# A change to a kernel

A Trainium2 kernel in raw Bass. Each change is traced through the code before it is run; then its result is given, and at the end why.

## The inputs

From the reference program:

~~~python
D_MODEL = 1024
BATCH = 1
SEQ = 512
DEPTH = 2
H_ATTN = 8
D_ATTN = 64
ATTN_QK = H_ATTN * 2 * D_ATTN
ATTN_V = H_ATTN * 2 * D_ATTN
Q_BLOCK = 128
N_BUCKETS = 32
MAX_DISTANCE = 128
H_MLSTM = 4
DK_MLSTM = 128
DV_MLSTM = 256
MLSTM_QK = H_MLSTM * DK_MLSTM
MLSTM_V = H_MLSTM * DV_MLSTM
N_MLSTM_GATES = 4
CONV_WIDTH = 3
MLSTM_CHUNK = 64
D_FF = ((8 * D_MODEL // 3 + 255) // 256) * 256
EPS = 1e-6
SPLIT_SIZES = (ATTN_QK, ATTN_QK, ATTN_V, MLSTM_QK, MLSTM_QK, MLSTM_V, MLSTM_V,
               N_MLSTM_GATES * H_MLSTM, D_MODEL, D_MODEL)
D_IN = 2 * ATTN_QK + ATTN_V + 2 * MLSTM_QK + 2 * MLSTM_V + N_MLSTM_GATES * H_MLSTM + 2 * D_MODEL
kernel_name = 'hybrid_diffattn_mlstm_encoder'
_drawn_inputs = setup_inputs
def setup_inputs(seed: int = 0) -> dict:
    key = jax.random.key(seed)
    ks = jax.random.split(key, 24)
    nrm = jax.random.normal
    D = D_MODEL
    def gain(k, n):
        return 1.0 + 0.05 * nrm(k, (DEPTH, n), jnp.float32)
    ib = 0.1 * nrm(ks[13], (DEPTH, 2, H_MLSTM), jnp.float32)
    fb = jnp.linspace(3.0, 6.0, H_MLSTM, dtype=jnp.float32) + 0.1 * nrm(ks[14], (DEPTH, 2, H_MLSTM), jnp.float32)
    return {
        'x': nrm(ks[0], (BATCH, SEQ, D), jnp.float32),
        'rel_bias': 0.5 * nrm(ks[1], (N_BUCKETS, H_ATTN), jnp.float32),
        'ln_mix_pre': gain(ks[2], D),
        'ln_mix_post': gain(ks[3], D),
        'ln_ffn_pre': gain(ks[4], D),
        'ln_ffn_post': gain(ks[5], D),
        'w_in': nrm(ks[6], (DEPTH, D, D_IN), jnp.float32) * D ** -0.5,
        'lambda_q1': 0.1 * nrm(ks[7], (DEPTH, D_ATTN), jnp.float32),
        'lambda_k1': 0.1 * nrm(ks[8], (DEPTH, D_ATTN), jnp.float32),
        'lambda_q2': 0.1 * nrm(ks[9], (DEPTH, D_ATTN), jnp.float32),
        'lambda_k2': 0.1 * nrm(ks[10], (DEPTH, D_ATTN), jnp.float32),
        'attn_subln': gain(ks[11], 2 * D_ATTN),
        'mlstm_conv': nrm(ks[12], (DEPTH, CONV_WIDTH, 2 * MLSTM_QK), jnp.float32) * CONV_WIDTH ** -0.5,
        'mlstm_gate_bias': jnp.concatenate([ib, fb], axis=1),
        'mlstm_norm': gain(ks[15], MLSTM_V),
        'w_branch_attn': nrm(ks[16], (DEPTH, ATTN_V, D), jnp.float32) * ATTN_V ** -0.5,
        'w_branch_mlstm': nrm(ks[17], (DEPTH, MLSTM_V, D), jnp.float32) * MLSTM_V ** -0.5,
        'w_out': nrm(ks[18], (DEPTH, D, D), jnp.float32) * D ** -0.5,
        'w_gate_up': nrm(ks[19], (DEPTH, D, 2 * D_FF), jnp.float32) * D ** -0.5,
        'w_down': nrm(ks[20], (DEPTH, D_FF, D), jnp.float32) * D_FF ** -0.5,
    }
def setup_inputs(seed=0):
    import zlib
    import numpy as np
    out = dict(_drawn_inputs(seed))
    spreads = {}
    factors = {'lambda_q2': 3.392}
    for name, (base, spread) in spreads.items():
        noise = np.random.default_rng([zlib.crc32(name.encode()), seed]).standard_normal(out[name].shape)
        drawn = base * np.exp(spread * noise) if base else spread * noise
        out[name] = __import__('jax').numpy.asarray(drawn.astype(out[name].dtype))
    for name, factor in factors.items():
        out[name] = (out[name] * factor).astype(out[name].dtype)
    return out
~~~

## The kernel

This version passes the check below. Parts that the changes do not touch are left out, as marked.

~~~python
import math
from contextlib import ExitStack, contextmanager
import concourse.bass as bass
from concourse import mybir
F32 = mybir.dt.float32
F32R = mybir.dt.float32r
ALU = mybir.AluOpType
ACT = mybir.ActivationFunctionType
P = 128
D = 1024
T = 512
KC = D // P
TB = T // P
HA = 8
DA = 64
HM = 4
DK = 128
DV = 256
DFF = 2816
FC = DFF // P
# ... lines 21 to 24 left out
U_GATE = 0
U_ATT = U_GATE + 2
U_MLSTM = U_ATT + 3 * HA
U_MERGE = U_MLSTM + 6 * HM
# ... lines 29 to 34 stand in the diff
C_MIX_PRE, C_MIX_POST, C_FFN_PRE, C_FFN_POST = 0, 8, 16, 24
C_HEAD = 32
C_SUBLN = C_HEAD + 8 * HM
C_BIAS_I, C_BIAS_F = C_SUBLN + 1, C_SUBLN + 2
C_LQ1, C_LQ2, C_LK1, C_LK2 = C_SUBLN + 3, C_SUBLN + 4, C_SUBLN + 5, C_SUBLN + 6
C_LAM_INIT, C_ONE_MINUS = C_SUBLN + 7, C_SUBLN + 8
SMALL = C_SUBLN + 9
TOEP = T + T - P
TOEP_SIZE = (P + 1) * 2 * T
class Count:
    def __init__(self):
        self.base, self.k = 0, 0
    def next(self, n=1):
        self.k += n
        return self.base + self.k
    def now(self):
        return self.base + self.k
@contextmanager
def loop(eng, n, per):
    with eng.Fori(0, n) as i:
        starts = {}
        for c, k in per.items():
            starts[c] = c.base, c.k
            c.base, c.k = c.now() + i * k, 0
        yield i
        assert all(c.k == k for c, k in per.items()), [(c.k, k) for c, k in per.items()]
    for c, k in per.items():
        c.base, c.k = starts[c][0], starts[c][1] + n * k
def hybrid_encoder(nc, depth, x_in, stream, small_in, rel_in, onehot_in, rows_dram, toep_dram, out):
    ctx = ExitStack()
    with ctx:
        sem = lambda name: ctx.enter_context(nc.semaphore(name))
        free = [nc.sbuf_base + (-nc.sbuf_base) % 64]
        def place(name, shape, dt, at=None):
# ... lines 69 to 76 left out
        def new(name, shape, dt=F32):
            return place(name, shape, dt)[0]
        ident = new("ident", [P, P])
        ones = new("ones", [P, T])
# ... lines 81 to 86 left out
        small = new("small", [P, SMALL])
        lam = new("lam", [P, 8])
# ... lines 89 to 93 left out
        h_hi = new("h_hi", [P, KC, T], F32R)
        h_lo = new("h_lo", [P, KC, T], F32R)
        y, _ = place("y", [P, KC, T], F32, h_at)
        sq = [new(f"sq{i}", [P, T]) for i in range(2)]
        hf = [new(f"hf{i}", [P, T]) for i in range(3)]
        rinv = new("rinv", [P, T])
        acc = hf[2]
# ... lines 101 to 117 left out
        at = m_at
# ... lines 119 to 134 left out
        at = work_at
# ... lines 136 to 140 left out
        at = work_at
# ... lines 142 to 149 left out
        qm, at = place("qm", [P, T], F32, at)
        km, at = place("km", [P, T], F32, at)
        vm_t = []
        for i in range(2):
            t_, _ = place(f"vm_t{i}", [P, T], F32, masked_at + i * T * 4)
            vm_t.append(t_)
        vm, at = place("vm", [P, TB, DV + 1], F32, at)
# ... lines 157 to 160 left out
        hm, at = place("hm", [P, TB, DV], F32, at)
        hp, at = place("hp", [P, 8], F32, at)
        hg, at = place("hg", [P, 2, 2, TB], F32, at)
        sel, at = place("sel", [P, 2, P], F32, at)
        dn, at = place("dn", [P, 4, TB], F32, at)
        assert at <= nc.sbuf_usable_end, at
        free[0] = max(free[0], at)
        at = work_at
        g_hi, at = place("g_hi", [P, KC, T], F32R, at)
        g_lo, at = place("g_lo", [P, KC, T], F32R, at)
# ... lines 171 to 176 left out
        f_hi, at = place("f_hi", [P, FC, T], F32R, mix_at)
        f_lo, at = place("f_lo", [P, FC, T], F32R, at)
# ... lines 179 to 182 left out
        pf, at = place("pf", [P, T], F32, at)
        assert at <= nc.sbuf_usable_end, at
        onehot, at = place("onehot", [N_BUCKETS, 2 * T], F32, work_at)
        relt, at = place("relt", [N_BUCKETS, HA], F32, at)
        rows, _ = place("rows", [HA, 2 * T], F32, rows_at)
        pj = [ctx.enter_context(nc.psum_tensor(f"pj{i}", [P, T], F32)) for i in range(2)]
        sc = [ctx.enter_context(nc.psum_tensor(f"sc{i}", [P, T], F32)) for i in range(2)]
        tp = [ctx.enter_context(nc.psum_tensor(f"tp{i}", [P, T], F32)) for i in range(2)]
        oa = ctx.enter_context(nc.psum_tensor("oa", [P, T], F32))
        mi = ctx.enter_context(nc.psum_tensor("mi", [P, T], F32))
# ... lines 193 to 200 left out
        s_mi_free = sem("mi_free")
# ... lines 202 to 207 left out
        s_x = sem("x_chunk_ready")
# ... lines 209 to 215 left out
        s_dve = sem("dve_chain")
        s_pool = sem("pool_chain")
        s_lam_in = sem("lambda_products_ready")
        s_lam_sum = sem("lambda_sums_ready")
        s_lam_exp = sem("lambda_exps_ready")
# ... lines 221 to 263 left out
        s_ff = sem("ffn_chunk_ready")
        s_y = sem("y_ready")
        s_sqy = sem("output_square_ready")
        s_sqacc = sem("output_square_added")
        s_acc = sem("output_squares_ready")
        s_accsum = sem("output_squares_summed")
# ... lines 270 to 274 left out
        def _(sp):
# ... lines 276 to 288 left out
        def _(pool):
# ... lines 290 to 292 left out
            pool.memset(ones[:], 1.0).then_inc(s_const, 1)
# ... lines 294 to 304 left out
            def split(i, s):
# ... lines 306 to 311 left out
                pool.tensor_tensor(w_hi[b][:], raw[s][:], zero[:].to_broadcast([P, D]), ALU.add).then_inc(s_hi, 1)
                pool.wait_ge(s_hi, n * RAW_SLOTS + (s + 1))
                pool.tensor_tensor(w_lo[b][:], raw[s][:], w_hi[b][:].bitcast(F32), ALU.subtract).then_inc(s_split, 1)
# ... lines 315 to 320 left out
        def _(pe):
            pj_use = [Count(), Count()]
            sc_use = [Count(), Count()]
            tp_use = [Count(), Count()]
            oa_use, mi_use = Count(), Count()
# ... lines 326 to 332 stand in the diff
            pe.wait_ge(s_in, 64)
            for i in range(2):
                pe.wait_ge(s_sc_free[i], sc_use[i].next())
                mm = pe.matmul(sc[i][0:HA, :], relt[:], onehot[:, i * T:(i + 1) * T], start=True, stop=True)
                mm.then_inc(s_rel, 1)
            def block_product(bank, b, k, hi, lo, kk, first, last):
                w = slice(k * P, (k + 1) * P)
                pe.matmul(pj[bank][:], w_hi[b][:, w], hi[:, kk, :], start=first, stop=False)
                pe.matmul(pj[bank][:], w_hi[b][:, w], lo[:, kk, :], start=False, stop=False)
                return pe.matmul(pj[bank][:], w_lo[b][:, w], hi[:, kk, :], start=False, stop=last)
            def product(l, u, uoff, bank, hi, lo, blocks, k0=0, first=True, last=True, at_chunk=None, chunk0=0):
                b = u % 2
                pe.wait_ge(s_split, l * UNITS + uoff + (u + 1))
                for k in range(blocks):
                    for work in (at_chunk or {}).get(chunk0 + k, ()):
                        work()
                    mm = block_product(bank, b, k, hi, lo, k0 + k, first and k == 0, last and k == blocks - 1)
                mm.then_inc(s_unit[b], 1)
            def tile(l, u, hi, lo, uoff=0, at_chunk=None, chunk0=0):
                pe.wait_ge(s_pj_free[u % 2], pj_use[u % 2].next())
                product(l, u, uoff, u % 2, hi, lo, KC, at_chunk=at_chunk, chunk0=chunk0)
            def tile_pair(l, u):
                for d in range(2):
                    pe.wait_ge(s_pj_free[d], pj_use[d].next())
                    pe.wait_ge(s_split, l * UNITS + (u + d + 1))
                for k in range(KC):
                    pe.wait_ge(s_h, hn.next())
                    for d in range(2):
                        mm = block_product(d, d, k, h_hi, h_lo, k, k == 0, k == KC - 1)
                        if k == KC - 1:
                            mm.then_inc(s_unit[d], 1)
            def sum_square(k):
                if k == 0:
                    pe.wait_ge(s_mi_free, mi_use.next())
                pe.wait_ge(s_sq, sqn.next())
                pe.matmul(mi[:], ones[:, 0:P], sq[k % 2][:], start=k == 0, stop=k == KC - 1).then_inc(s_squsd, 1)
# ... lines 369 to 375 stand in the diff
            tpi = [0]
            def transpose4(srcs, done):
                b = tpi[0] % 2
                tpi[0] += 1
                pe.wait_ge(s_tp_free[b], tp_use[b].next())
                for j, src in enumerate(srcs):
                    mm = pe.transpose(tp[b][:, j * P:(j + 1) * P], src, ident[:])
                mm.then_inc(done, 1)
            def taken(bank):
                pe.wait_ge(s_pj_free[bank], pj_use[bank].now() + 1)
            def v_transpose(h):
                taken(h % 2)
                transpose4([v_t[:, j * P:(j + 1) * P] for j in range(TB)], s_vtr)
            def scores(p, qb):
                for c in range(2):
                    pe.wait_ge(s_sc_free[c], sc_use[c].next())
                    q = q_hl[p][:, c, qb * P:(qb + 1) * P]
                    pe.matmul(sc[c][:], q, k_hh[p][:, c, :], start=True, stop=False)
                    pe.matmul(sc[c][:], q, k_l0[p][:, c, :], start=False, stop=True).then_inc(s_sc, 1)
            def a_transpose(kb):
                if kb == 0:
                    pe.wait_ge(s_a, an.next(TB))
                transpose4([s_tile[2 * qb][:, kb * P:(kb + 1) * P] for qb in range(TB)], s_atr)
            def values(p, kb):
                if kb == 0:
                    pe.wait_ge(s_vtok, vtokn.next())
                    pe.wait_ge(s_oa_free, oa_use.next())
                pe.wait_ge(s_at, atn.next())
                mm = pe.matmul(oa[:], v_tok[p][:, kb, :], a_t[kb][:], start=kb == 0, stop=kb == TB - 1)
                if kb == TB - 1:
                    mm.then_inc(s_pv, 1)
            def head_sum():
                pe.wait_ge(s_sqa, sqan.next())
                pe.wait_ge(s_mi_free, mi_use.next())
# ... lines 410 to 430 stand in the diff
                         oa_use: 2, mi_use: 2, hparn: 1, qmn: 1, vmtokn: 2, amn: 1, hnn: 1}
            per_layer = {pj_use[0]: 71, pj_use[1]: 71,
# ... lines 433 to 448 stand in the diff
                    pe.wait_ge(s_ready, cnt.next())
                    for j in range(TB):
                        mm = pe.transpose(sc[i][:, j * P:(j + 1) * P], src[:, j * P:(j + 1) * P], ident[:])
                    mm.then_inc(s_gtr, 1)
                step(l, 0, before=False)
                with loop(pe, HA // 2 - 1, per_pair) as i:
                    step(l, 1, i * 2)
                    step(l, 2, i * 2)
                step(l, HA - 1)
                for kb in range(TB):
                    a_transpose(kb)
# ... lines 460 to 468 stand in the diff
                        pe.matmul(bank[:], sel[:, d, :], neg_m[:], start=True, stop=True).then_inc(s_bc, 1)
                    for j in range(2, 4):
                        tile(l, U_MLSTM + j, h_hi, h_lo, h * 6)
                    for e in range(2):
                        pe.wait_ge(s_tp_free[e], tp_use[e].next())
                        taken(e)
                        for j in range(TB):
# ... lines 476 to 478 left out
                    for jb in range(TB):
# ... lines 480 to 482 left out
                    tile(l, U_MLSTM + 4, h_hi, h_lo, h * 6)
                    pe.wait_ge(s_am, amn.next())
                    pe.wait_ge(s_vmtok, vmtokn.next(2))
                    for tb in range(TB):
                        pair = [(oa, s_oa_free, oa_use), (mi, s_mi_free, mi_use)] if tb % 2 == 0 else \
                            [(tp[0], s_tp_free[0], tp_use[0]), (tp[1], s_tp_free[1], tp_use[1])]
                        for d, (bank, s_free, use) in enumerate(pair):
                            pe.wait_ge(s_free, use.next())
                            js = range(tb + 1) if d == 0 else range(tb, TB)
                            for jb in js:
                                mm = pe.matmul(bank[:, 0:DV + 1], d_tile[4 * d + jb][:, tb * P:(tb + 1) * P],
# ... lines 494 to 505 stand in the diff
                    tile(l, U_MERGE + 1, h_hi, h_lo, i * 4)
                    pe.wait_ge(s_mo, mon.now())
                    tile(l, U_MERGE + 2, a_hi, a_lo, i * 4)
                    tile(l, U_MERGE + 3, m_hi, m_lo, i * 4)
                pe.wait_ge(s_mg, mgn.next(8))
                for j in range(KC):
                    tile(l, U_OUT + j, g_hi, g_lo)
                sum_output()
                for k in range(KC):
                    sum_square(k)
                tile_pair(l, U_FFN)
# ... lines 517 to 528 stand in the diff
            chain = Count()
            def link(ins):
                ins.then_inc(s_act, 1)
                act.wait_ge(s_act, chain.next())
            squsd, xn, hfn, lamn, gfmn, vtrn, maxn, atrn, pvn, ssan, rfn = (Count() for _ in range(11))
            sqaccn, accsumn = Count(), Count()
            hparn, bcn, maskn, cvn, vmtrn, hmn, mon, mgn, ffn, yn = (Count() for _ in range(10))
# ... lines 536 to 540 left out
            for i in range(2):
                act.wait_ge(s_rel, i + 1)
                link(act.activation(rows[:, i * T:(i + 1) * T], sc[i][0:HA, :], ACT.Copy))
                act.sem_inc(s_sc_free[i], 1)
            act.sem_inc(s_rows, 1)
            def log_exp_table():
                act.preload_act_table_set("natural_log_exp_and_others")
            def square(src, k):
                if k >= 2:
                    act.wait_ge(s_squsd, squsd.now() + (k - 1))
                act.activation(sq[k % 2][:], src, ACT.Square).then_inc(s_sq, 1)
            def rinv_from_mi(width, ready):
                link(act.activation(rinv[:], mi[:], ACT.Ln, scale=1.0 / width, bias=eps[:]))
                act.sem_inc(s_mi_free, 1)
                act.activation(rinv[:], rinv[:], ACT.Exp, scale=-0.5).then_inc(ready, 1)
            def norm_before():
                for k in range(KC):
                    act.wait_ge(s_x, xn.next())
                    square(x[:, k, :], k)
                act.wait_ge(s_squsd, squsd.next(KC))
                rinv_from_mi(D, s_rinv)
                for k in range(KC):
                    act.wait_ge(s_hf, hfn.next())
                    act.activation(h_hi[:, k, :], hf[k % 3][:], ACT.Copy).then_inc(s_hhi, 1)
            def norm_after():
                log_exp_table()
                for j in range(KC):
                    act.wait_ge(s_y, yn.next())
# ... lines 569 to 575 stand in the diff
                act.wait_ge(s_unit[u % 2], unit(l, u, extra))
                ins = act.activation(dst, pj[u % 2][:], func, scale=scale, bias=bias_ap)
                if done is None:
                    ins.then_inc(s_pj_free[u % 2], 1)
                else:
                    link(ins)
                    act.sem_inc(s_pj_free[u % 2], 1)
                    act.sem_inc(done, 1)
# ... lines 584 to 587 left out
            def from_tp(dst, done, cnt, s_full):
# ... lines 589 to 592 left out
                act.sem_inc(s_tp_free[b], 1)
                act.sem_inc(done, 1)
            lanes = [slice(c * DA, (c + 1) * DA) for c in range(2)]
            def q_high(l, h, extra):
                u = U_ATT + 3 * h
                act.wait_ge(s_unit[u % 2], unit(l, u, extra))
                for c, r in enumerate(lanes):
                    last = act.activation(q_hl[h % 2][r, c, :], pj[u % 2][r, :], ACT.Copy, scale=DA ** -0.5)
                last.then_inc(s_qkhi, 1)
            def k_high(l, h, extra):
                u = U_ATT + 3 * h + 1
                act.wait_ge(s_unit[u % 2], unit(l, u, extra))
                for c, r in enumerate(lanes):
                    for dst in lanes:
                        last = act.activation(k_hh[h % 2][dst, c, :], pj[u % 2][r, :], ACT.Copy)
                last.then_inc(s_qkhi, 1)
            def v_out(l, h, extra):
                evac(l, U_ATT + 3 * h + 2, extra, v_t[:])
            def v_tokens(p):
# ... lines 612 to 632 stand in the diff
                act.wait_ge(s_toep, 16 * HA)
                load_bias(0, 0, 0)
                k_high(l, 0, 0)
                v_out(l, 0, 0)
                def step(h, pairs=0, before=True):
                    p = h % 2
                    def exp(t):
                        act.wait_ge(s_max, maxn.next())
                        act.activation(s_tile[t][:], s_tile[t][:], ACT.Exp, bias=stat[:, 1, t:t + 1],
                                       accum_out=stat[:, 2, t:t + 1]).then_inc(s_exp, 1)
                    if h < HA - 1:
# ... lines 644 to 647 left out
                    if h < HA - 1:
# ... lines 649 to 680 left out
                with loop(act, HM, per_mlstm) as h:
                    for qk in (qm, km):
                        act.wait_ge(s_cv, cvn.next())
                        last = act.activation(qk[:], qk[:], ACT.Silu)
                    last.then_inc(s_qm, 1)
                    log_exp_table()
                    act.wait_ge(s_hpar, hparn.next())
                    for d in range(2):
                        act.wait_ge(s_bc, bcn.next())
                        act.wait_ge(s_mask, maskn.next())
                        for jb in range(TB):
# ... lines 692 to 697 left out
                            last = act.activation(tile_[:, me], masked[d][:, jb, :], ACT.Exp, bias=b)
                        link(last)
                        act.sem_inc(s_tp_free[d], 1)
                        act.sem_inc(s_dexp, 1)
                    evac(l, U_MLSTM + 2, h * 3, vm_t[0][:])
                    evac(l, U_MLSTM + 3, h * 3, vm_t[1][:])
                    for e in range(2):
# ... lines 705 to 707 left out
                        act.sem_inc(s_tp_free[e], 1)
                        act.sem_inc(s_vmtok, 1)
                    evac(l, U_MLSTM + 4, h * 3, sig_o[0][:], func=ACT.Sigmoid)
                    log_exp_table()
                    for tb in range(TB):
                        act.wait_ge(s_hm, hmn.next())
                        last = act.activation(sq[tb // 2][:, tb % 2 * DV:(tb % 2 + 1) * DV], hm[:, tb, :], ACT.Square, accum_out=dn[:, 2, tb:tb + 1])
                    link(last)
                    link(act.activation(dn[:, 2, :], dn[:, 2, :], ACT.Ln, scale=1.0 / DV, bias=eps[:]))
                    act.activation(dn[:, 3, :], dn[:, 2, :], ACT.Exp, scale=-0.5).then_inc(s_rm, 1)
                    evac(l, U_MLSTM + 5, h * 3, sig_o[1][:], s_so, ACT.Sigmoid)
                    act.wait_ge(s_mo, mon.next(2))
                with loop(act, KC, {mgn: 1}) as i:
                    for j, dst in enumerate((sga, sgm)):
                        act.wait_ge(s_unit[j], unit(l, U_MERGE + j, i * 2))
                        act.activation(dst[:], pj[j][:], ACT.Sigmoid).then_inc(s_sg, 1)
# ... lines 724 to 729 stand in the diff
                    act.wait_ge(s_ff, ffn.next())
                norm_after()
            act.wait_ge(s_x, xn.next(KC))
            act.dma_start(out.rearrange("(k p) t -> p k t", p=P), x[:]).then_inc(s_out, 16)
            act.wait_ge(s_out, 16)
        @block.vector
        def _(dve):
            chain = Count()
            def link(ins):
# ... lines 739 to 745 stand in the diff
            def at(t_, i):
                return t_[:, bass.ds(i, 1), :].rearrange("p a t -> p (a t)")
            def norm_before(g):
                dve.wait_ge(s_rinv, rinvn.next())
                def low(k):
                    dve.wait_ge(s_hhi, hhin.next())
                    dve.tensor_tensor(h_lo[:, k, :], hf[k % 3][:], h_hi[:, k, :].bitcast(F32),
                                      ALU.subtract).then_inc(s_h, 1)
                for k in range(KC):
                    if k >= 3:
                        dve.wait_ge(s_h, hn.next())
                    dve.scalar_tensor_tensor(out=hf[k % 3][:], in0=x[:, k, :], scalar=small[:, g + k:g + k + 1],
                                             in1=rinv[:], op0=ALU.mult, op1=ALU.mult).then_inc(s_hf, 1)
# ... lines 759 to 761 left out
                hn.next(3)
            def norm_after(l, last_units, g):
                for j, u in enumerate(last_units):
                    dve.wait_ge(s_unit[u % 2], unit(l, u))
# ... lines 766 to 790 stand in the diff
                                       1.0, None, ALU.mult))
                dve.tensor_tensor(lam[:, 0:2], small[:, C_LQ1:C_LQ1 + 2], small[:, C_LK1:C_LK1 + 2],
# ... lines 793 to 801 stand in the diff
                    dve.wait_ge(s_qkhi, qkhin.next())
                    for c, (r, dst) in enumerate(zip(lanes, lanes[::-1])):
                        last = dve.scalar_tensor_tensor(out=q_hl[h % 2][dst, c, :], in0=pj[h % 2][r, :], scalar=DA ** -0.5,
                                                        in1=q_hl[h % 2][r, c, :].bitcast(F32),
                                                        op0=ALU.mult, op1=ALU.subtract)
                    last.then_inc(s_pj_free[h % 2], 1)
                def k_low(h):
                    dve.wait_ge(s_qkhi, qkhin.next())
                    for c, r in enumerate(lanes):
                        last = dve.tensor_tensor(k_l0[h % 2][r, c, :], pj[1 - h % 2][r, :],
                                                 k_hh[h % 2][r, c, :].bitcast(F32), ALU.subtract)
                    last.then_inc(s_pj_free[1 - h % 2], 1)
                for k_l in k_l0:
                    for c, r in enumerate(lanes[::-1]):
                        dve.memset(k_l[r, c, :].bitcast(F32), 0.0)
                back = (slice(32, 64), slice(None, None, -1))
                dve.wait_ge(s_gif, gifn.next())
                dve.wait_ge(s_gln, gln.next())
                link(dve.scalar_tensor_tensor(out=log_f[:], in0=g_f[:], scalar=0.0, in1=g_abs[:],
                                              op0=ALU.min, op1=ALU.subtract))
                link(dve.tensor_tensor_scan(cum_f[:], ones[:], log_f[:], 0.0, ALU.mult, ALU.add))
                link(dve.tensor_tensor_scan(cum_f[back], ones[32:64, :], log_f[back], 0.0, ALU.mult, ALU.add))
                link(dve.tensor_tensor(g_rel[:], g_i[:], cum_f[:], ALU.subtract))
                q_low(0)
                link(dve.tensor_tensor_scan(m_run[:], g_rel[:], g_rel[:], 0.0, ALU.max, ALU.max))
# ... lines 827 to 832 stand in the diff
                    dve.tensor_copy(dst[:].rearrange("p b n -> p (b n)"), sc[i][:]).then_inc(s_sc_free[i], 1)
                def combine(qb):
                    p0, p1 = s_tile[2 * qb], s_tile[2 * qb + 1]
                    dve.wait_ge(s_exp, expn.next(2))
                    link(dve.reciprocal(stat[:, 3, 2 * qb:2 * qb + 2], stat[:, 2, 2 * qb:2 * qb + 2]))
                    link(dve.tensor_scalar(stat[:, 4, qb:qb + 1], stat[:, 3, 2 * qb + 1:2 * qb + 2], lam[:, 5:6],
                                           None, ALU.mult))
                    link(dve.tensor_scalar(p1[:], p1[:], stat[:, 4, qb:qb + 1], None, ALU.mult))
                    dve.scalar_tensor_tensor(out=p0[:], in0=p0[:], scalar=stat[:, 3, 2 * qb:2 * qb + 1],
                                             in1=p1[:], op0=ALU.mult, op1=ALU.add).then_inc(s_a, 1)
                def head_output(h):
                    dve.wait_ge(s_ra, ran.next())
                    dve.scalar_tensor_tensor(out=at(a_hi, h), in0=oa[:], scalar=lam[:, 6:7], in1=rinv[:],
                                             op0=ALU.mult, op1=ALU.mult)
                    link(dve.scalar_tensor_tensor(out=hf[0][:], in0=oa[:], scalar=lam[:, 6:7], in1=rinv[:],
                                                  op0=ALU.mult, op1=ALU.mult))
                    dve.sem_inc(s_oa_free, 1)
                    link(dve.tensor_tensor(at(a_lo, h), hf[0][:], at(a_hi, h).bitcast(F32), ALU.subtract))
                    dve.sem_inc(s_rinv_free, 1)
                def step(h, passed=0, before=True):
                    b = h % 2
                    dve.wait_ge(s_bias[b], biasn[b].next(16))
                    if before:
                        dve.wait_ge(s_atr, atrn.next(TB))
                    for t in range(8):
                        qb = t // 2
                        dve.wait_ge(s_sc, scn.next())
                        dve.memset(junk[:], 0.0)
                        link(dve.tensor_tensor_reduce(out=s_tile[t][:], in0=sc[t % 2][:],
                                                      in1=bias[b][:, T - P - qb * P:2 * T - P - qb * P],
                                                      scale=1.0, scalar=-3e38, op0=ALU.add, op1=ALU.max,
                                                      accum_out=stat[:, 0, t:t + 1]))
                        dve.sem_inc(s_sc_free[t % 2], 1)
                        dve.tensor_scalar(stat[:, 1, t:t + 1], stat[:, 0, t:t + 1], -1.0, None,
                                          ALU.mult).then_inc(s_max, 1)
                        if t % 2 == 1 and t >= 3:
                            combine(qb - 1)
                        if h < HA - 1 and t in (1, 5):
                            (q_low if t == 1 else k_low)(h + 1)
                    combine(TB - 1)
                    if before:
                        head_output(passed + (h - 1))
                step(0, before=False)
                with loop(dve, HA // 2 - 1, per_pair) as i:
                    step(1, i * 2)
                    step(2, i * 2)
                step(HA - 1)
                head_output(HA - 1)
                with loop(dve, HM, per_mlstm) as h:
                    dve.tensor_scalar(hp[:], small[:, bass.ds(h * 8 + C_HEAD, 8)], 1.0, None, ALU.mult)
                    for g, src in enumerate((gcol, ecol)):
                        for d in range(2):
                            dve.tensor_scalar(hg[:, g, d, :], src[:, :, bass.ds(h + 32 * d, 1)].rearrange("p b a -> p (b a)"),
                                              1.0, None, ALU.mult)
                    dve.memset(vm[:, :, DV:DV + 1], 1.0)
                    for d in range(2):
                        last = dve.tensor_scalar(sel[:, d, :], ident[:, bass.ds(h + 32 * d, 1)].to_broadcast([P, P]),
                                                 1.0, None, ALU.mult)
                    link(last)
                    dve.sem_inc(s_hpar, 1)
                    for j, cv in enumerate((qm, km)):
                        bank = pj[j]
                        dve.wait_ge(s_unit[j], unit(l, U_MLSTM + j, h * 3))
                        link(dve.tensor_scalar(cv[:], bank[:], hp[:, 3 * j + 1:3 * j + 2], None, ALU.mult))
                        link(dve.scalar_tensor_tensor(out=cv[:, 1:T], in0=bank[:, 0:T - 1], scalar=hp[:, 3 * j:3 * j + 1],
                                                      in1=cv[:, 1:T], op0=ALU.mult, op1=ALU.add))
# ... lines 899 to 901 left out
                        dve.sem_inc(s_pj_free[j], 1)
                        dve.sem_inc(s_cv, 1)
                    for d, mask in enumerate((mask_fw, mask_bw)):
                        dve.wait_ge(s_bc, bcn.next())
                        dve.tensor_tensor(masked[d][:], tp[d][:].rearrange("p (b n) -> p b n", b=TB),
                                          mask[:].unsqueeze(1).to_broadcast([P, TB, P]), ALU.add).then_inc(s_mask, 1)
                    dve.wait_ge(s_dexp, dexpn.next(2))
                    for jb in range(TB):
                        dve.wait_ge(s_st, stn.next())
                        for d in range(2):
                            r = slice(jb * P, T) if d == 0 else slice(0, (jb + 1) * P)
                            t_ = d_tile[4 * d + jb]
                            last = dve.scalar_tensor_tensor(out=t_[:, r], in0=sc[jb % 2][:, r], scalar=DK ** -0.5,
                                                            in1=t_[:, r], op0=ALU.mult, op1=ALU.mult)
                        if jb < TB - 1:
                            last.then_inc(s_sc_free[jb % 2], 1)
                    link(last)
                    dve.sem_inc(s_sc_free[1], 1)
                    dve.sem_inc(s_am, 1)
                    for tb in range(TB):
                        dve.wait_ge(s_num, numn.next(2))
                        f, b_ = (oa, mi) if tb % 2 == 0 else (tp[0], tp[1])
                        for d, bank in enumerate((f, b_)):
                            last = dve.tensor_scalar(dn[:, d, tb:tb + 1], bank[:, DV:DV + 1], -1.0,
                                                     hg[:, 1, d, tb:tb + 1], ALU.mult, ALU.max)
                        link(last)
                        for d, bank in enumerate((f, b_)):
                            last = dve.tensor_tensor(dn[:, d, tb:tb + 1], bank[:, DV:DV + 1],
# ... lines 930 to 935 left out
                        for s in ((s_oa_free, s_mi_free) if tb % 2 == 0 else s_tp_free):
                            dve.sem_inc(s, 1)
                        dve.sem_inc(s_hm, 1)
                    dve.wait_ge(s_rm, rmn.next())
                    for tb in range(TB):
                        last = dve.tensor_scalar(hm[:, tb, :], hm[:, tb, :], dn[:, 3, tb:tb + 1], None, ALU.mult)
                    last.then_inc(s_hn, 1)
                    dve.wait_ge(s_so, son.next())
                    for e in range(2):
# ... lines 945 to 948 left out
                        dve.sem_inc(s_sc_free[e], 1)
                        link(dve.tensor_scalar(at(m_hi, c), hf[e][:], 1.0, None, ALU.mult))
                        dve.tensor_tensor(at(m_lo, c), hf[e][:], at(m_hi, c).bitcast(F32), ALU.subtract).then_inc(s_mo, 1)
                with loop(dve, KC, {chain: 4, sgn: 2}) as i:
                    for j in range(2):
                        dve.wait_ge(s_sg, sgn.next())
                        dve.sem_inc(s_pj_free[j], 1)
                    dve.wait_ge(s_unit[0], unit(l, U_MERGE + 2, i * 2))
                    dve.tensor_tensor(mg_a[:], pj[0][:], sga[:], ALU.mult).then_inc(s_pj_free[0], 1)
                    dve.wait_ge(s_unit[1], unit(l, U_MERGE + 3, i * 2))
                    link(dve.tensor_tensor(mg_m[:], pj[1][:], sgm[:], ALU.mult))
                    dve.sem_inc(s_pj_free[1], 1)
# ... lines 961 to 963 left out
                    dve.sem_inc(s_mg, 1)
                norm_after(l, [U_OUT + j for j in range(KC)], C_MIX_POST)
                norm_before(C_FFN_PRE)
                with loop(dve, FC, {chain: 3, siln: 1}) as i:
                    dve.wait_ge(s_sil, siln.next())
                    dve.sem_inc(s_pj_free[0], 1)
                    dve.wait_ge(s_unit[1], unit(l, U_FFN + 1, i))
                    link(dve.tensor_tensor(pf[:], pj[1][:], sil[0][:], ALU.mult))
                    dve.sem_inc(s_pj_free[1], 1)
                    link(dve.tensor_scalar(at(f_hi, i), pf[:], 1.0, None, ALU.mult))
                    link(dve.tensor_tensor(at(f_lo, i), pf[:], at(f_hi, i).bitcast(F32), ALU.subtract))
                    dve.sem_inc(s_ff, 1)
                norm_after(l, [U_DOWN + 3 * j + 2 for j in range(KC)], C_FFN_POST)
def kernel(**inputs):
# ... lines 978 to 988 left out
    small = np.zeros((depth, P, SMALL), f4)
    n_qk = HA * 2 * DA
    for l in range(depth):
# ... lines 992 to 1001 left out
        for h in range(HA):
            for j in range(3):
                s[U_ATT + 3 * h + j] = wt[HA * j + h]
        m0 = 3 * HA
        for h in range(HM):
            order = [m0 + h, m0 + HM + h, m0 + 2 * HM + 2 * h, m0 + 2 * HM + 2 * h + 1,
                     m0 + 4 * HM + 2 * h, m0 + 4 * HM + 2 * h + 1]
            for j, n in enumerate(order):
                s[U_MLSTM + 6 * h + j] = wt[n]
        gates = tiles(w[:, cols + 4 * HM:])
        wa, wm = tiles(a["w_branch_attn"][l]), tiles(a["w_branch_mlstm"][l])
        for i in range(KC):
            for j, t in enumerate([gates[i], gates[KC + i], wa[i], wm[i]]):
                s[U_MERGE + 4 * i + j] = t
        s[U_OUT:U_OUT + KC] = tiles(a["w_out"][l])
        gu = tiles(a["w_gate_up"][l])
        for i in range(FC):
            s[U_FFN + 2 * i], s[U_FFN + 2 * i + 1] = gu[i], gu[FC + i]
# ... lines 1020 to 1026 stand in the diff
                         (C_FFN_POST, "ln_ffn_post")]:
            sm[:, c0:c0 + KC] = a[name][l].reshape(KC, P).T
        conv = a["mlstm_conv"][l].reshape(3, 2, HM, P)
        for h in range(HM):
# ... lines 1031 to 1033 left out
            sm[:, c0 + 6:c0 + 8] = a["mlstm_norm"][l].reshape(HM, 2, P)[h].T
# ... lines 1035 to 1038 left out
        sm[:, C_LAM_INIT] = lam_init
# ... lines 1040 to 1052 left out
    args = [nc.dram_tensor(k, v.shape, F32, kind="ExternalInput").ap() for k, v in arrays.items()]
# ... lines 1054 to 1059 left out
~~~

## The check

Each version is built for the chip and then run in the instruction-level simulator with its race detector on. The run must end, and the outputs must be finite and agree with the reference within bounds. A version can fail by a data race, a semaphore race, a deadlock, NaN or inf, wrong values, a read of memory that it has not written, or a refusal by the build. The simulator fills memory that was never written with NaN and refuses most reads of bytes that still belong to an earlier tile.

## Change 1, to the kernel above

~~~diff
--- before.py
+++ after.py
@@ -29,6 +29,7 @@
 U_OUT = U_MERGE + 4 * KC
 U_FFN = U_OUT + KC
 U_DOWN = U_FFN + 2 * FC
+DOWN_BLOCKS = [FC // 3 + (part < FC % 3) for part in range(3)]
 UNITS = U_DOWN + 3 * KC
 RAW_SLOTS = 4
 SPLIT_SLOTS = 2
@@ -326,7 +327,7 @@
             sqn, hn, vtokn, an, atn, sqan = (Count() for _ in range(6))
             lamn, greln, gemn = Count(), Count(), Count()
             hparn, qmn, vmtokn, amn, hnn = (Count() for _ in range(5))
-            mon, mgn, ffn, accn = Count(), Count(), Count(), Count()
+            mon, mgn, ffn, accn, sqyn = (Count() for _ in range(5))
             for s in [*s_pj_free, *s_sc_free, *s_tp_free, s_oa_free, s_mi_free]:
                 pe.sem_inc(s, 1)
             pe.wait_ge(s_const, 7)
@@ -369,7 +370,9 @@
             def sum_output():
                 pe.wait_ge(s_acc, accn.next())
                 pe.wait_ge(s_mi_free, mi_use.next())
-                pe.matmul(mi[:], ones[:, 0:P], acc[:], start=True, stop=True).then_inc(s_accsum, 1)
+                pe.matmul(mi[:], ones[:, 0:P], acc[:], start=True, stop=False)
+                pe.wait_ge(s_sqy, sqyn.next(KC))
+                pe.matmul(mi[:], ones[:, 0:P], sq[(KC - 1) % 2][:], start=False, stop=True).then_inc(s_accsum, 1)
             def proj(l, h, hoff=0, at_chunk=None):
                 for j in range(3):
                     tile(l, U_ATT + 3 * h + j, h_hi, h_lo, 3 * hoff, at_chunk, j * KC)
@@ -410,21 +413,22 @@
                 pe.matmul(mi[:], ones[:, 0:P], sqa[:], start=True, stop=True).then_inc(s_ssa, 1)
             def step(l, h, hoff=0, before=True):
                 p = h % 2
+                last = h == HA - 1
                 at = {3: [lambda: v_transpose(h)]}
+                def place_at(c, work, *args):
+                    at.setdefault(c, []).append(lambda: work(*args))
                 for qb in range(TB):
-                    at.setdefault(8 + 4 * qb, []).append(lambda qb=qb: scores(p, qb))
+                    place_at(6 + 3 * qb if last else 8 + 4 * qb, scores, p, qb)
                 if before:
                     for kb in range(TB):
-                        at.setdefault(4 + kb, []).append(lambda kb=kb: a_transpose(kb))
-                        at.setdefault(6 + kb, []).append(lambda kb=kb: values(1 - p, kb))
-                    at[14] = [head_sum]
-                if h < HA - 1:
+                        place_at(4 + kb, a_transpose, kb)
+                        place_at(6 + kb, values, 1 - p, kb)
+                    place_at(13 if last else 14, head_sum)
+                if last:
+                    for j in range(2):
+                        tile(l, U_MLSTM + j, h_hi, h_lo, 0, at, j * KC)
+                else:
                     proj(l, h + 1, hoff, at)
-                else:
-                    taken((h + 1) % 2)
-                    for c in sorted(at):
-                        for work in at[c]:
-                            work()
             per_pair = {pj_use[0]: 3, pj_use[1]: 3, sc_use[0]: 8, sc_use[1]: 8, tp_use[0]: 5, tp_use[1]: 5,
                         oa_use: 2, mi_use: 2, vtokn: 2, an: 8, atn: 8, sqan: 2}
             per_mlstm = {pj_use[0]: 3, pj_use[1]: 3, sc_use[0]: 3, sc_use[1]: 3, tp_use[0]: 4, tp_use[1]: 4,
@@ -433,16 +437,16 @@
                          sc_use[0]: 32 + 4 * 3 + 1, sc_use[1]: 32 + 4 * 3 + 1,
                          tp_use[0]: 20 + 4 * 4, tp_use[1]: 20 + 4 * 4,
                          oa_use: 8 + 4 * 2, mi_use: 4 + 1 + 8 + 4 * 2,
-                         sqn: 16, accn: 2, hn: 16, vtokn: 8, an: 32, atn: 32, sqan: 8, lamn: 1,
+                         sqn: 16, accn: 2, sqyn: 16, hn: 16, vtokn: 8, an: 32, atn: 32, sqan: 8, lamn: 1,
                          greln: 1, gemn: 1, hparn: 4, qmn: 4, vmtokn: 8, amn: 4, hnn: 4,
                          mon: 8, mgn: 8, ffn: FC}
             with loop(pe, depth, per_layer) as l:
+                for k in range(KC):
+                    sum_square(k)
+                tile_pair(l, U_GATE)
                 pe.wait_ge(s_lam_in, lamn.next())
                 pe.wait_ge(s_mi_free, mi_use.next())
                 pe.matmul(mi[:, 0:2], ones[:, 0:P], lam[:, 0:2], start=True, stop=True).then_inc(s_lam_sum, 1)
-                for k in range(KC):
-                    sum_square(k)
-                tile_pair(l, U_GATE)
                 proj(l, 0)
                 for i, (src, s_ready, cnt) in enumerate([(g_rel, s_grel, greln), (g_abs, s_gem, gemn)]):
                     pe.wait_ge(s_sc_free[i], sc_use[i].next())
@@ -460,9 +464,7 @@
                 for kb in range(TB):
                     values(1, kb)
                 head_sum()
-                with loop(pe, HM, per_mlstm) as h:
-                    for j in range(2):
-                        tile(l, U_MLSTM + j, h_hi, h_lo, h * 6)
+                def mlstm(h, more):
                     pe.wait_ge(s_hpar, hparn.next())
                     for d, bank in enumerate(tp):
                         pe.wait_ge(s_tp_free[d], tp_use[d].next())
@@ -494,12 +496,19 @@
                                                vm[:, jb, :], start=jb == js[0], stop=jb == js[-1])
                             mm.then_inc(s_num, 1)
                     tile(l, U_MLSTM + 5, h_hi, h_lo, h * 6)
+                    if more:
+                        tile(l, U_MLSTM + 6, h_hi, h_lo, h * 6)
                     pe.wait_ge(s_hn, hnn.next())
                     for e in range(2):
                         pe.wait_ge(s_sc_free[e], sc_use[e].next())
                         for tb in range(TB):
                             mm = pe.transpose(sc[e][:, tb * P:(tb + 1) * P], hm[:, tb, e * P:(e + 1) * P], ident[:])
                         mm.then_inc(s_htr, 1)
+                    if more:
+                        tile(l, U_MLSTM + 7, h_hi, h_lo, h * 6)
+                with loop(pe, HM - 1, per_mlstm) as h:
+                    mlstm(h, True)
+                mlstm(HM - 1, False)
                 mon.next(2 * HM)
                 with loop(pe, KC, {pj_use[0]: 2, pj_use[1]: 2}) as i:
                     tile(l, U_MERGE, h_hi, h_lo, i * 4)
@@ -517,12 +526,13 @@
                 with loop(pe, FC - 1, {pj_use[0]: 1, pj_use[1]: 1}) as i:
                     tile(l, U_FFN + 2, h_hi, h_lo, i * 2)
                     tile(l, U_FFN + 3, h_hi, h_lo, i * 2)
-                pe.wait_ge(s_ff, ffn.next(FC))
+                pe.wait_ge(s_ff, ffn.next(FC - 1))
                 for j in range(KC):
                     pe.wait_ge(s_pj_free[j % 2], pj_use[j % 2].next())
-                    for part, blocks in enumerate((8, 8, FC - 16)):
-                        product(l, U_DOWN + 3 * j + part, 0, j % 2, f_hi, f_lo, blocks, 8 * part,
-                                part == 0, part == 2)
+                    for part, blocks in enumerate(DOWN_BLOCKS):
+                        k0 = sum(DOWN_BLOCKS[:part])
+                        product(l, U_DOWN + 3 * j + part, 0, j % 2, f_hi, f_lo, blocks, k0, part == 0, part == 2,
+                                {FC - 1: [lambda: pe.wait_ge(s_ff, ffn.next())]} if j == 0 else None, k0)
                 sum_output()
         @block.scalar
         def _(act):
@@ -569,7 +579,7 @@
                     if j >= 2:
                         act.wait_ge(s_sqacc, sqaccn.now() + (j - 1))
                     act.activation(sq[j % 2][:], y[:, j, :], ACT.Square).then_inc(s_sqy, 1)
-                sqaccn.next(KC)
+                sqaccn.next(KC - 2)
                 act.wait_ge(s_accsum, accsumn.next())
                 rinv_from_mi(D, s_rinv)
             def evac(l, u, extra, dst, done=None, func=ACT.Copy, scale=1.0, bias_ap=0.0):
@@ -612,21 +622,21 @@
                 from_tp(v_tok[p][:].rearrange("p b n -> p (b n)"), s_vtok, vtrn, s_vtr)
             per_pair = {chain: 2 * (1 + 4 + 1), maxn: 16, vtrn: 2, atrn: 8, pvn: 2, ssan: 2, rfn: 2}
             per_mlstm = {chain: 7, hparn: 1, bcn: 2, maskn: 2, cvn: 2, vmtrn: 2, hmn: TB, mon: 2}
-            per_layer = {chain: 84, squsd: 16, sqaccn: 16, accsumn: 2, xn: 16, hfn: 16, lamn: 1,
+            per_layer = {chain: 84, squsd: 16, sqaccn: 12, accsumn: 2, xn: 16, hfn: 16, lamn: 1,
                          gfmn: 1, vtrn: 8, maxn: 64, atrn: 32, pvn: 8, ssan: 8, rfn: 9, hparn: 4, bcn: 8, maskn: 8,
                          cvn: 8, vmtrn: 8, hmn: 4 * TB, mon: 8, mgn: 8, ffn: FC, yn: 16}
             with loop(act, depth, per_layer) as l:
                 log_exp_table()
-                act.wait_ge(s_lam_sum, lamn.next())
-                link(act.activation(lam[:, 2:4], mi[:, 0:2], ACT.Exp))
-                act.sem_inc(s_mi_free, 1)
-                act.sem_inc(s_lam_exp, 1)
                 norm_before()
                 evac(l, U_GATE, 0, g_i[:], func=ACT.Identity, bias_ap=small[:, C_BIAS_I:C_BIAS_I + 1])
                 evac(l, U_GATE + 1, 0, g_f[:], s_gif, ACT.Identity, bias_ap=small[:, C_BIAS_F:C_BIAS_F + 1])
                 link(act.activation(g_abs[:], g_f[:], ACT.Abs))
                 link(act.activation(g_abs[:], g_abs[:], ACT.Exp, scale=-1.0))
                 act.activation(g_abs[:], g_abs[:], ACT.Ln, bias=one[:]).then_inc(s_gln, 1)
+                act.wait_ge(s_lam_sum, lamn.next())
+                link(act.activation(lam[:, 2:4], mi[:, 0:2], ACT.Exp))
+                act.sem_inc(s_mi_free, 1)
+                act.sem_inc(s_lam_exp, 1)
                 q_high(l, 0, 0)
                 act.wait_ge(s_gfm, gfmn.next())
                 act.activation(g_abs[:], g_fm[:], ACT.Exp, scale=-1.0).then_inc(s_gem, 1)
@@ -724,6 +734,7 @@
                     act.wait_ge(s_mg, mgn.next())
                 norm_after()
                 norm_before()
+                act.preload_act_table(ACT.Silu)
                 with loop(act, FC, {ffn: 1}) as i:
                     act.wait_ge(s_unit[0], unit(l, U_FFN, i))
                     act.activation(sil[0][:], pj[0][:], ACT.Silu).then_inc(s_sil, 1)
@@ -739,7 +750,7 @@
                 ins.then_inc(s_dve, 1)
                 dve.wait_ge(s_dve, chain.next())
             rinvn, hhin, gln, gtr, scn, expn, ran, lamn, gifn = (Count() for _ in range(9))
-            hn, sqyn, atrn, qkhin = Count(), Count(), Count(), Count()
+            hn, sqyn, atrn, qkhin, xn = (Count() for _ in range(5))
             lanes = [slice(c * DA, (c + 1) * DA) for c in range(2)]
             biasn = [Count(), Count()]
             bcn, dexpn, stn, numn, rmn, htrn, son, sgn, siln = (Count() for _ in range(9))
@@ -766,25 +777,38 @@
                     link(dve.tensor_scalar(y[:, j, :], pj[j % 2][:], 1.0, None, ALU.mult))
                     dve.sem_inc(s_pj_free[j % 2], 1)
                     dve.sem_inc(s_y, 1)
+                    if j == KC - 1:
+                        sqyn.next()
+                        break
                     dve.wait_ge(s_sqy, sqyn.next())
                     if j == 0:
                         link(dve.tensor_scalar(acc[:], sq[0][:], 1.0, None, ALU.mult))
                     else:
                         link(dve.tensor_tensor(acc[:], acc[:], sq[j % 2][:], ALU.add))
-                    dve.sem_inc(s_sqacc, 1)
-                dve.sem_inc(s_acc, 1)
+                    dve.sem_inc(s_sqacc if j < KC - 2 else s_acc, 1)
                 dve.wait_ge(s_rinv, rinvn.next())
+                first = chain.now()
+                def add(k):
+                    dve.wait_ge(s_dve, first + (k + 1))
+                    dve.tensor_tensor(x[:, k, :], x[:, k, :], hf[k % 2][:], ALU.add).then_inc(s_x, 1)
                 for k in range(KC):
-                    link(dve.scalar_tensor_tensor(out=hf[k % 2][:], in0=y[:, k, :], scalar=small[:, g + k:g + k + 1],
-                                                  in1=rinv[:], op0=ALU.mult, op1=ALU.mult))
-                    dve.tensor_tensor(x[:, k, :], x[:, k, :], hf[k % 2][:], ALU.add).then_inc(s_x, 1)
+                    if k >= 2:
+                        dve.wait_ge(s_x, xn.now() + (k - 1))
+                    dve.scalar_tensor_tensor(out=hf[k % 2][:], in0=y[:, k, :], scalar=small[:, g + k:g + k + 1],
+                                             in1=rinv[:], op0=ALU.mult, op1=ALU.mult).then_inc(s_dve, 1)
+                    if k >= 1:
+                        add(k - 1)
+                add(KC - 1)
+                chain.next(KC)
+                xn.next(KC)
             per_pair = {chain: 2 * (8 + 3 * 4 + 2), scn: 16, expn: 16, ran: 2, atrn: 8, qkhin: 4, biasn[0]: 16, biasn[1]: 16}
             per_mlstm = {chain: 1 + 3 * 2 + 1 + 5 * 4 + 2 * 2, bcn: 2, dexpn: 2, stn: 4, numn: 8, rmn: 1, htrn: 2, son: 1}
-            per_layer = {chain: 459, rinvn: 4, hhin: 16, gln: 1, gtr: 2, scn: 64, expn: 64, ran: 8, lamn: 1, gifn: 1,
+            per_layer = {chain: 457, rinvn: 4, hhin: 16, gln: 1, gtr: 2, scn: 64, expn: 64, ran: 8, lamn: 1, gifn: 1,
                          biasn[0]: 64, biasn[1]: 64, bcn: 8, dexpn: 8, stn: 16, numn: 32, rmn: 4, htrn: 8,
-                         son: 4, sgn: 16, siln: FC, hn: 16, sqyn: 16, atrn: 28, qkhin: 16}
+                         son: 4, sgn: 16, siln: FC, hn: 16, sqyn: 16, atrn: 28, qkhin: 16, xn: 16}
             dve.wait_ge(s_const, 7)
             dve.wait_ge(s_in, 64)
+            xn.next(KC)
             dve.sem_inc(s_x, KC)
             with loop(dve, depth, per_layer) as l:
                 link(dve.tensor_scalar(small[:], small_all[:, bass.ds(l, 1), :].rearrange("p a c -> p (a c)"),
@@ -793,9 +817,6 @@
                                   ALU.mult).then_inc(s_lam_in, 1)
                 dve.tensor_tensor(lam[:, 6:7], small[:, C_SUBLN:C_SUBLN + 1], small[:, C_ONE_MINUS:C_ONE_MINUS + 1],
                                   ALU.mult)
-                dve.wait_ge(s_lam_exp, lamn.next())
-                link(dve.tensor_tensor(lam[:, 4:5], lam[:, 3:4], lam[:, 2:3], ALU.subtract))
-                link(dve.tensor_tensor(lam[:, 5:6], lam[:, 4:5], small[:, C_LAM_INIT:C_LAM_INIT + 1], ALU.subtract))
                 norm_before(C_MIX_PRE)
                 dve.sem_inc(s_rinv_free, 1)
                 def q_low(h):
@@ -827,6 +848,9 @@
                 link(dve.tensor_tensor_scan(m_run[back], g_rel[back], g_rel[back], 0.0, ALU.max, ALU.max))
                 dve.tensor_tensor(g_fm[:], cum_f[:], m_run[:], ALU.add).then_inc(s_gfm, 1)
                 dve.tensor_scalar(neg_m[:], m_run[:], -1.0, None, ALU.mult).then_inc(s_grel, 1)
+                dve.wait_ge(s_lam_exp, lamn.next())
+                link(dve.tensor_tensor(lam[:, 4:5], lam[:, 3:4], lam[:, 2:3], ALU.subtract))
+                link(dve.tensor_tensor(lam[:, 5:6], lam[:, 4:5], small[:, C_LAM_INIT:C_LAM_INIT + 1], ALU.subtract))
                 k_low(0)
                 for i, dst in enumerate((gcol, ecol)):
                     dve.wait_ge(s_gtr, gtr.next())
@@ -1020,7 +1044,8 @@
         dn = tiles(a["w_down"][l])
         for j in range(KC):
             for part in range(3):
-                c = dn[j][:, part * D:(part + 1) * D]
+                k0 = sum(DOWN_BLOCKS[:part]) * P
+                c = dn[j][:, k0:k0 + DOWN_BLOCKS[part] * P]
                 s[U_DOWN + 3 * j + part][:, :c.shape[1]] = c
         sm = small[l]
         for c0, name in [(C_MIX_PRE, "ln_mix_pre"), (C_MIX_POST, "ln_mix_post"), (C_FFN_PRE, "ln_ffn_pre"),
~~~

### Trace

1. Hunks in order.
- `DOWN_BLOCKS` = [8, 7, 7] for FC = 22.
- PE gains counter `sqyn`.
- `sum_output`: second matmul into `mi` from `sq[1]`, behind `s_sqy`.
- PE `step`: the last head runs under tiles `U_MLSTM`, `U_MLSTM+1` (`pj[0]`, `pj[1]`); `taken((h+1)%2)` is removed.
- Lambda matmul (`mi[:, 0:2]`) moves after `tile_pair(l, U_GATE)`.
- `mlstm(h, more)`: q and k tiles of the next head move into the current head.
- Down projection: wait on `s_ff` split into 21 + 1.
- ACT: `sqaccn` 6 per call, lambda Exp moved, Silu preload added.
- DVE `norm_after`: last square not added, `s_acc` at j = 6, `hf`/`x` loop pipelined with `s_dve`, `s_x`.
- DVE lambda wait moved before `k_low(0)`.
- Host: `w_down` cut by `DOWN_BLOCKS`.

2. `s_sqacc` counts. DVE increments it for j = 0..5: 6 per call, 12 per layer, matching `sqaccn: 12`. ACT at j waits `now + (j-1)`: j = 2 needs 1, j = 7 needs 6, the add of j = 5 that last read `sq[1]`. ACT j = 6 needs 5, the add of j = 4 from `sq[0]`. `s_acc` rises once per call at j = 6; `accn: 2` holds. DVE `chain`: one link fewer per call, 459 − 2 = 457; the 8 `s_dve` increments are booked by `chain.next(KC)`. DVE `sqyn`: 7 + 1 = 8 per call.

3. `sum_output`. `s_sqy` ≥ 8, then 16, is the Square of j = 7 into `sq[1]`. `acc` holds j = 0..6, so the sum is complete, with `start=True` then `start=False` in one bank. Is `sq[1]` overwritten under the matmul? The next Square in `norm_before` follows `act.wait_ge(s_accsum, ...)`, raised by that matmul. `acc` is `hf[2]`, next written after `s_rinv`, also behind `s_accsum`.

4. Pipelined residual. `xn` starts at 8, equal to `dve.sem_inc(s_x, KC)`. First call: k = 2 waits `s_x` ≥ 9, the `add(0)` that read `hf[0]`, issued at k = 1. k = 7 waits 14, `add(5)`, reader of `hf[1]`. `add(k)` waits `first + k + 1`, the write of `hf[k % 2]`. After `add(7)` the next `hf` write waits on `s_rinv`, which needs all eight `s_x` through ACT. `xn: 16` is two calls.

5. Lambda move, deadlock test. `mi` use order on PE: squares (use 1), lambda (use 2). ACT frees after `rinv_from_mi`, then after the Exp: same order. The lambda matmul waits `s_lam_in`, raised by DVE at layer start, and the free from `rinv_from_mi`. ACT reaches `s_lam_sum` after the two gate evacs, which need only `tile_pair`. DVE `q_low(0)` needs ACT `q_high`, which follows the Exp; `s_lam_exp` is raised before that. `lam[:, 5:6]` is written by a link before the first `combine`. Next layer's write of `lam[:, 0:2]` follows this layer's `s_lam_exp` wait.

6. Parity in step 7. U_ATT = 2, U_MLSTM = 26: tile 26 takes `pj[0]` and weight slot 0, as head 8's q would. Head 7 used units 23, 24, 25: banks 1, 0, 1. Tile 26 waits for the free of unit 24, `k_low(7)` at t = 5 of DVE step 6, which needs only earlier PE work. Chunk 3: `taken(1)` waits `pj_use[1].now() + 1`, the evac of unit 25 into `v_t`. Tile 27 then waits the same value.

7. The removed `taken(0)`. It ordered `scores(1, ·)` after `k_low(7)`; tile 26's own `s_pj_free[0]` wait is that same count and precedes chunk 0. `q_low(7)` freed `pj[1]` before unit 25 started. The order is kept.

8. Chunk plan for step 7, over chunks 0..15: v_transpose 3; a_transpose 4..7; scores 6, 9, 12, 15; values 6..9; head_sum 13. All keys are reached. The new point is `scores(1, 0)` at chunk 6, inserted before `a_transpose(2)`, and ahead of `a_transpose(3)`. Its waits are `s_sc_free` from t = 6, 7 of DVE step 6, which need nothing later. DVE step 7 waits `s_atr` for all four transposes before writing `s_tile`; PE reaches chunk 7 after `values(0, 0)`, which needs ACT's `a_t[0]` and `s_oa_free` from `head_output(5)` in DVE step 6. `scores(1,1)` at 9 needs DVE t = 0, 1, available after chunk 7. Does ACT block on `exp(t)` before a copy PE needs? The order of ACT's `step` is left out. `exp(0)`, `exp(1)` need chunks 6, 7; `exp(2)` needs chunk 9, which precedes only `values(0, 3)` at chunk 9, and `s_pv`. `head_sum` at 13 lies between scores 2 and 3, as 14 lies between scores 1 and 2 earlier; the previous last step ran 8, 12, 14, 16, 20, so head_sum moves one score later. If ACT waits `s_ssa` before `exp(4)` or `exp(5)`: DVE t = 4, 5 free `sc` before `combine(1)` waits... t = 5 frees `sc[1]`, and scores 2 needs frees of t = 2, 3 only, where `combine(0)` needs `exp(0..1)`. PE reaches 13 without `exp(4)`; no cycle forms from the printed lines.

9. `pj` held across the end of attention. Tiles 26, 27 stay in PSUM until the DVE mLSTM loop; the tail (a_transpose, values, head_sum) uses `tp`, `oa`, `mi` only. DVE writes `qm`, `km` at the same place in its stream as before.

10. `mlstm(h, True)`. Unit order is unchanged: +2..+5, then +6, +7. Tile +6 waits `pj[0]` free from ACT's evac of +4, which precedes the `s_hm` waits. It runs before `s_hn`, needing nothing from it. Tile +7 waits the evac of +5, after `s_rm` on ACT, with no need of `s_htr`. DVE head h+1 frees both after the convolution; tiles +2, +3 wait on those. Counts per trip: `pj[0]` +2, +4, +6 = 3, `pj[1]` 3. Totals: 2 + 18 + 4 = 24 tiles as before. `taken(e)` still names the evac of +2, +3. Straight-line `mlstm(3, False)` uses `uoff` 18, and `loop` advances counters by 3 trips.

11. Down projection. k0 = 0, 8, 15; chunks 15..21 in part 2, so key 21 fires at k = 6 for j = 0 and waits `s_ff` ≥ 22 before reading `f_hi[:, 21]`. `ffn` totals 22. Host cut widths 1024, 896, 896 match. `pj[0]` for j = 0 waits the free of unit `U_FFN+42`, raised after `s_sil`; DVE's last trip reads `pj[1]`, another bank. `y` aliases `h`: DVE writes it after part 2 of j = 0, after all FFN matmuls, since the Trainium skill page "TensorE: Matmul & The Clock Gate" states that matmuls complete in program order.

12. `act.preload_act_table(ACT.Silu)` is a new call; the Trainium skill does not say whether the builder offers it. `norm_after` reloads the log-exp set.

13. Forecast. Counts agree and no printed cycle or unordered access was found. The riskiest new access is the write of `hf[k % 2]` over the in-flight add, closed by `dve.wait_ge(s_x, xn.now() + (k - 1))`; the open points are ACT's unprinted `step` order and the preload call. A pass is expected.

Verdict before the run: it passes the check (chance of passing: 77 in 100).

### Result

The version failed with a data race.

~~~text
RaceCondition: Single-core race (core 0)
WRITE(s0_84) without proper synchronization with prior op READ(s0_84) which is PE instruction #5214, but this WRITE is only synchronized with PE instructions through #5210.
Prior Instruction I-1144 :  PE Matmult wait:S[tp_free0]>=R[PE_tmp_1141] out=[dt.float32@tp0_set:[[512, 128], [1, 128]]] in=[dt.float32@ident_49_set:[[128, 128], [1, 128]], dt.float32@s0_84_set+256:[[512, 128], [1, 128]]] start_tensor_calc=True stop_tensor_calc=True is_transpose=True tile_size=(128, 128) tile_position=(0, 0) 
Current Instruction I-4576 : DVE TENSOR_TENSOR_REDUCE_ADD_MAX out=[dt.float32@s0_84_set:[[512, 128], [1, 512]], dt.float32@stat_98_set:[[40, 128], [1, 1]]] in=[dt.float32@sc0_set:[[512, 128], [1, 512]], dt.float32@bias1_109_set+384:[[896, 128], [1, 512]], -300000000000000000000000000000000000000, 1] isa_opcode=174 verify=True op_name=TENSOR_TENSOR_REDUCE_ADD_MAX rd1_en=True subdim=0 shape=CustomDveShape.TTSS imm2=0.0 row=1 perf_max=0 stateful=False 
~~~

## Trying a fix

The message: DVE's `tensor_tensor_reduce` into `s_tile[0]`, with `bias1` and `sc0` (an odd head, t = 0), is ordered after PE #5210 only, while transpose #5214 reads offset 256 (kb = 2). PE raises `s_atr` 32 times per layer: four per step for heads 1 to 7, and four after `step(l, HA - 1)`. DVE books `atrn: 28`. So in the second layer head 7 waits for 28 + 28 = 56, but its four transposes end at 32 + 28 = 60. Before the change, scores at chunk 8 followed all four, so `s_sc` hid the shortfall. The change put `scores(1, 0)` at chunk 6, ahead of transposes 2 and 3. The repair must book the last four increments. Doing so mends the stale wait for every head and keeps the new schedule; moving scores back would only hide it. The other printed per-layer counts examined show no such shortfall.

~~~diff
--- before.py
+++ after.py
@@ -806,5 +806,5 @@
             per_layer = {chain: 457, rinvn: 4, hhin: 16, gln: 1, gtr: 2, scn: 64, expn: 64, ran: 8, lamn: 1, gifn: 1,
                          biasn[0]: 64, biasn[1]: 64, bcn: 8, dexpn: 8, stn: 16, numn: 32, rmn: 4, htrn: 8,
-                         son: 4, sgn: 16, siln: FC, hn: 16, sqyn: 16, atrn: 28, qkhin: 16, xn: 16}
+                         son: 4, sgn: 16, siln: FC, hn: 16, sqyn: 16, atrn: 32, qkhin: 16, xn: 16}
             dve.wait_ge(s_const, 7)
             dve.wait_ge(s_in, 64)
@@ -902,4 +902,5 @@
                     step(2, i * 2)
                 step(HA - 1)
+                atrn.next(TB)
                 head_output(HA - 1)
                 with loop(dve, HM, per_mlstm) as h:
~~~

The count becomes 28 + 4 = 32 per layer, so head 7 of the second layer waits for 60, past all four of its transposes. The first layer's waits keep their values. The longer waits could expose a deadlock, but the first layer already waits for the same transposes at head 7, and chunks up to 7 need only DVE step 6 and ACT copies. A further fault behind this one, in ACT's left-out lines or later in the second layer, is the remaining risk. Chance of passing: 86 in 100.

The patched version passed the check.

The pass confirms that booking the last four `s_atr` increments closes the race with the new schedule kept; the patched version was not run on a chip. It cures the fault and gives up no part of the change. "Mends the stale wait for every head" is too wide: it moves the waits of heads 1 to 7 in the second layer, and head 0 has none. "Need only DVE step 6 and ACT copies" leaves out Pool's `s_split`.

## Why change 1 failed

A wait for at least a count by itself orders only the work behind the increments inside that count. A counter carried across the layer loop must therefore advance by all that the other engine raises per trip, unless some other wait orders the accesses that the short count leaves out. Before the change the passing kernel had the same short count. PE program order protected these lines: scores began after all the transposes of a step, so the `s_sc` wait covered them.

The Trainium skill page "Trainium Architecture — The Big Picture" calls unsynchronized access to the same memory by two engines a real hazard, so a chip could transpose head 7's scores in place of head 6's weights (not run).

The trace in hindsight. Step 8 found the place: `scores(1, 0)` "inserted before `a_transpose(2)`, and ahead of `a_transpose(3)`". It closed the suspicion with "DVE step 7 waits `s_atr` for all four transposes before writing `s_tile`". That assumed the wait value matches PE's increments, and no number was formed. The statement holds in the first layer and fails in the second.

The printed code showed the mismatch. The DVE `per_layer` line in the diff has `atrn: 28`, while ACT's has `atrn: 32`. Step 9 mentioned the tail of transposes without counting its increments. "Counts agree" in step 13 is therefore false, and the `hf` write it ranked riskiest was not the fault. The trace named no second fault. The preload call left open in step 12 is untouched by the repair, and the patched version passed with it.

To carry over. When a reordering removes an ordering that came from one engine's program order, the explicit wait that now carries it must be recounted: total increments per trip of the outer loop against the waiter's counter step, evaluated in the second layer as well as the first.
